# A change to a kernel

A Trainium2 kernel in Tile for eight cores. Each change is traced through the code before it is run; then its result is given, and at the end why.

## The inputs

From the reference program:

~~~python
D_MODEL = 1024
BATCH = 1
SEQ = 2048
DEPTH = 1
DEC_BATCH = 1
DEC_SEQ = 256
PAST_LEN = 128
MIX_WIDTH = D_MODEL
FNET_WIDTH = D_MODEL // 2
FNET_GROUPS = 4
FNET_GROUP_DIM = FNET_WIDTH // FNET_GROUPS
RET_WIDTH = MIX_WIDTH - FNET_WIDTH
RET_HEADS = 4
RET_HEAD_DIM = RET_WIDTH // RET_HEADS
D_FF = 4 * D_MODEL
CHUNK = 128
ROPE_BASE = 10000.0
EPS = 1e-6
N_MOD = 6
IN_WIDTH = FNET_WIDTH + 4 * RET_WIDTH
SPLITS = (FNET_WIDTH, FNET_WIDTH + RET_WIDTH, FNET_WIDTH + 2 * RET_WIDTH, FNET_WIDTH + 3 * RET_WIDTH)
DECAY_OFFSET_FWD = 0.0
DECAY_OFFSET_BWD = 0.5
kernel_name = "hymba_fnet_retnet_adaln_encoder"
_drawn_inputs = setup_float32
def setup_float32(seed: int = 0) -> dict:
    key = jax.random.key(0)
    ks = jax.random.split(key, 16)
    f32 = jnp.float32
    nrm = lambda k, shape, s: jax.random.normal(k, shape, f32) * s
    return {
        "x_prompt": nrm(ks[0], (BATCH, SEQ, D_MODEL), 1.0),
        "x_sample": nrm(ks[1], (DEC_BATCH, DEC_SEQ, D_MODEL), 1.0),
        "c_prompt": nrm(ks[2], (BATCH, D_MODEL), 1.0),
        "c_sample": nrm(ks[3], (DEC_BATCH, D_MODEL), 1.0),
        "ada_w": nrm(ks[4], (DEPTH, D_MODEL, N_MOD * D_MODEL), 0.5 * D_MODEL ** -0.5),
        "ada_b": nrm(ks[5], (DEPTH, N_MOD * D_MODEL), 0.02),
        "norm_mix": 1.0 + nrm(ks[6], (DEPTH, D_MODEL), 0.02),
        "w_in": nrm(ks[7], (DEPTH, D_MODEL, IN_WIDTH), D_MODEL ** -0.5),
        "w_fnet": nrm(ks[8], (DEPTH, FNET_GROUPS, FNET_GROUP_DIM, FNET_GROUP_DIM), FNET_GROUP_DIM ** -0.5),
        "w_out": nrm(ks[9], (DEPTH, MIX_WIDTH, D_MODEL), MIX_WIDTH ** -0.5),
        "norm_mlp": 1.0 + nrm(ks[10], (DEPTH, D_MODEL), 0.02),
        "w_mlp_in": nrm(ks[11], (DEPTH, D_MODEL, D_FF), D_MODEL ** -0.5),
        "w_mlp_out": nrm(ks[12], (DEPTH, D_FF, D_MODEL), D_FF ** -0.5),
        "norm_final": 1.0 + nrm(ks[13], (D_MODEL,), 0.02),
    }
def setup_float32(seed=0):
    import zlib
    import numpy as np
    out = dict(_drawn_inputs(seed))
    spreads = {}
    factors = {'norm_mix': 8.0, 'norm_mlp': 6.355, 'norm_final': 2.75}
    for name, (base, spread) in spreads.items():
        noise = np.random.default_rng([zlib.crc32(name.encode()), seed]).standard_normal(out[name].shape)
        drawn = base * np.exp(spread * noise) if base else spread * noise
        out[name] = __import__('jax').numpy.asarray(drawn.astype(out[name].dtype))
    for name, factor in factors.items():
        out[name] = (out[name] * factor).astype(out[name].dtype)
    return out
def setup_inputs():
    return {k: jnp.asarray(v).astype(jnp.bfloat16) for k, v in setup_float32(0).items()}
~~~

## The kernel

This version passes the check below. Parts that the changes do not touch are left out, as marked.

~~~python
import math
import numpy as np
import ml_dtypes
import concourse.bass as bass
import concourse.tile as tile
from concourse import mybir
from concourse.libnrt import PhysicalAddress, get_dma_mask_from_physical, logical_to_physical_core_id
BF = mybir.dt.bfloat16
F32 = mybir.dt.float32
ACT = mybir.ActivationFunctionType
ALU = mybir.AluOpType
AX = mybir.AxisListType
SP_, SS_ = 2048, 256
D = 1024
EPS = 1e-6
GROUPS = [list(range(8))]
_AX8 = ("core_a", "core_b", "hbm")
def input_shard_spec():
    return {
        "x_sample": (None, _AX8, None),
    }
def _bf(a):
    return np.ascontiguousarray(np.asarray(a, np.float32)).astype(ml_dtypes.bfloat16)
def _tables():
    T = {}
# ... lines 26 to 47 left out
    def rot(pos):
        ang = pos[..., None] * inv
        c, s = np.cos(ang), np.sin(ang)
        return np.stack([np.concatenate([c, c], -1), np.concatenate([-s, s], -1)], -2)
# ... lines 52 to 82 left out
def kernel(tc, ins, outs):
    nc = tc.nc
    T = {k: nc.inline_tensor(v, name="tab_" + k) for k, v in _tables().items()}
    V, S, G, PE = nc.vector, nc.scalar, nc.gpsimd, nc.tensor
    MULT, ADD, SUB = ALU.mult, ALU.add, ALU.subtract
    DEP = mybir.DependencyInfo(mybir.DependencyClass.Sync, mybir.DependencyReason.DATA)
    SCHED = mybir.DependencyInfo(mybir.DependencyClass.NoSync, mybir.DependencyReason.SCHED_ONLY)
    triggers = []
    def exchange(pairs, stream, after=None, **pat):
        outs_ = [o for o, _ in pairs]
        with tc.collective(replica_groups=GROUPS, shared_outs=outs_, sems=1, stream=stream) as cc:
            (recv,) = cc.sems
            inc = 0
            for o, i in pairs:
                inc += cc.remote_dma_broadcast_einops(o, i, remote_sem=recv, **pat)
                if after is not None:
                    tc.add_manual_dep(cc.last_trigger.ins, after.ins.name, DEP)
                if triggers:
                    tc.add_manual_dep(cc.last_trigger.ins, triggers[-1].ins.name, SCHED)
                triggers.append(cc.last_trigger)
            cc.wait_inc(recv, inc, acquire=outs_)
    def route(arm, rank):
        mine = arm.logical % 8
        node = arm.node_id_4
        me = logical_to_physical_core_id(arm.logical, node)
        peer = logical_to_physical_core_id(arm.logical - mine + rank, node)
        pa = PhysicalAddress.from_phys(peer, node_id=node)
        return pa.pnc, pa.rid, get_dma_mask_from_physical(me, peer)
# ... lines 111 to 129 left out
    def load(out, in_, after=None, lag=2):
        d = nc.sync.dma_start(out=out, in_=in_)
        if after is not None:
            tc.add_manual_dep(d.ins, after.ins.name, DEP)
        if len(bulk) >= lag:
            tc.add_manual_dep(d.ins, bulk[-lag].ins.name, DEP)
        bulk.append(d)
        return d
    ORD = {mybir.EngineType.PE, mybir.EngineType.DVE, mybir.EngineType.Activation, mybir.EngineType.SP}
    with (tc.sbuf_pool(name="A", bufs=1) as A, tc.psum_pool(name="ps", bufs=1) as PSP,
          tc.manual_schedule(engines=ORD)):
        def mm(shape=(128, 512), dt=F32):
            return PSP.tile(list(shape), dt, name="mm", tag="mm", bufs=5)
        def trp(shape):
            return PSP.tile(list(shape), BF, name="tr", tag="tr", bufs=2)
        def small(shape):
            return PSP.tile(list(shape), F32, name="sm", tag="sm", bufs=1)
        def sb(name, shape, dt=BF, tag=None, bufs=1):
            return A.tile(list(shape), dt, name=name, tag=tag or name, bufs=bufs)
        def ring(name, shape=(128, 8, 512)):
            return A.tile(list(shape), BF, name=name, tag="w", bufs=11)
        def sl(name):
            return T[name][bass.ds(pid, 1)].squeeze(0)
        adaw = ins["ada_w"][0].rearrange("(k p) n -> p k n", p=128)
        winv = ins["w_in"][0].rearrange("(k p) n -> p k n", p=128)
        adaA = sb("adaA", (128, 8, 256))
        craw = sb("craw", (16, 128))
        xp = sb("xp", (128, 2, 1024), tag="xp")
        xsm = sb("xsm", (32, 1024), tag="xsm")
        identb = sb("identb", (128, 128))
        S.preload_act_table_set("silu_and_others")
        win = [None] * 5
        win[0] = ring("win0")
        S.dma_start(out=win[0][:, 0:8:4, :], in_=winv[:, 0:8:4, 0:512])
        S.dma_start(out=craw[0:8, :], in_=ins["c_prompt"][0].rearrange("(k p) -> k p", p=128))
        S.dma_start(out=craw[8:16, :], in_=ins["c_sample"][0].rearrange("(k p) -> k p", p=128))
        graw = sb("graw", (56, 128))
        graw2 = sb("graw2", (16, 128))
        pid = nc.sync.partition_id()
        G.memset(identb[:], 0.0)
        G.affine_select(out=identb[:], in_=identb[:], compare_op=ALU.not_equal, fill=1.0, base=0,
                        pattern=[[-1, 128]], channel_multiplier=1)
        nc.sync.dma_start(out=adaA[:], in_=adaw[:, :, bass.ds(pid * 256, 256)])
        nc.sync.dma_start(out=xp[:, 0, :], in_=ins["x_prompt"][0][bass.ds(pid * 128, 128), :])
        nc.sync.dma_start(out=xp[:, 1, :], in_=ins["x_prompt"][0][bass.ds(pid * -128 + 1920, 128), :])
        nc.sync.dma_start(out=graw[8:56, :], in_=ins["ada_b"][0].rearrange("(k p) -> k p", p=128))
        nc.sync.dma_start(out=graw[0:8, :], in_=ins["norm_mix"][0].rearrange("(k p) -> k p", p=128))
        nc.sync.dma_start(out=xsm[:], in_=ins["x_sample"][0])
        load(win[0][:, 1:8:4, :], winv[:, 1:8:4, 0:512])
        eps = sb("eps", (128, 1), F32)
        V.memset(eps[:], EPS)
        onesb = sb("onesb", (128, 512))
        V.memset(onesb[:], 1.0)
        cT = sb("cT", (128, 8, 32))
        V.memset(cT[:], 0.0)
        ssq = sb("ssq", (128, 5), F32)
        V.memset(ssq[:], 1.0)
        def warm(n, tag="mm", bufs=5):
            pw = PSP.tile([128, 512], F32, name="pw", tag=tag, bufs=bufs)
            for _ in range(n):
                PE.matmul(pw[:], lhsT=onesb[:, 0:128], rhs=onesb[:], start=True, stop=True)
        warm(8)
        csil = sb("csil", (16, 128))
        junk = sb("junk", (128, 1024), tag="rsq", bufs=2)
        S.activation(csil[:], craw[:], ACT.Silu)
        S.preload_act_table_set("natural_log_exp_and_others")
        pc = trp([128, 16])
        PE.transpose(pc[:], csil[:], identb[0:16, 0:16])
        V.tensor_copy(cT[:, :, 0:2], pc[:].rearrange("p (c k) -> p k c", c=2))
        def mods_mm(wt, Q, nm):
            pm = small([128, 128])
            for k in range(8):
                for q in range(Q):
                    PE.matmul(pm[q * 32:(q + 1) * 32, :], lhsT=cT[:, k, :], rhs=wt[:, k, q * 128:(q + 1) * 128],
                              start=(k == 0), stop=(k == 7), skip_group_check=True)
            mo = sb("mo" + nm, (128, 128))
            last = (S.copy if nm == "B" else V.tensor_copy)(mo[0:32 * Q], pm[0:32 * Q])
            mg = sb("mg" + nm, (Q, 2, 8, 128), tag="st" if nm == "A" else "adaA")
            exchange([(mg[:, c], mo[c:32 * Q:32, :]) for c in range(2)], "m" + nm, repeat="R q f -> S q R f")
            return mg, last
        def mods_t(mg, Q, bT, nm):
            pt = trp([128, 8, 2, Q])
            for r in range(8):
                for c in range(2):
                    PE.transpose(pt[:, r, c, :], mg[:, c, r, :], identb[0:Q, 0:Q])
            mt = sb("mt" + nm, (128, 8 * Q, 2), F32)
            for c in range(2):
                V.tensor_tensor(mt[:, :, c].rearrange("p (r q) -> p r q", r=8), pt[:, :, c, :],
                                bT.rearrange("p (r q) -> p r q", r=8), ADD)
            return mt
        xT = sb("xT", (128, 8, 288))
        hT = sb("hT", (128, 8, 288))
        dg = sb("dg", (128, 2, 128), tag="rt1", bufs=2)
        xns = sb("xns", (32, 1024), tag="xns")
        rawT = []
        def raw_t(t):
            pt = PSP.tile([128, 8, 128], BF, name="rawt", tag="sm", bufs=1) if t else mm((128, 8, 128), BF)
            for k in range(8):
                PE.transpose(pt[:, k, :], xp[:, t, k * 128:(k + 1) * 128], identb[:])
            rawT.append(pt)
        junk2 = sb("junk2", (128, 1024), tag="rsq", bufs=2)
        bia = sb("bia", (128, 2), F32)
        lnv = sb("lnv", (128, 3), F32)
        rstd = sb("rstd", (128, 3), F32)
        def rst(t, P=128):
            S.activation(lnv[0:P, t:t + 1], ssq[0:P, t:t + 1], ACT.Ln, bias=eps[0:P, :], scale=1.0 / D)
            S.activation(rstd[0:P, t:t + 1], lnv[0:P, t:t + 1], ACT.Exp, scale=-0.5)
        mgA, moA = mods_mm(adaA, 2, "A")
        gT = sb("gT", (128, 72), F32)
        for a in (2, 3):
            load(win[0][:, a:8:4, :], winv[:, a:8:4, 0:512], after=moA, lag=9)
        raw_t(0)
        xt_ = [mm((128, 2, 2, 128)) for _ in range(4)]
        warm(2, "tr", 2)
        pg = trp((128, 56))
        PE.transpose(pg[:], graw[:], identb[0:56, 0:56])
        for t in range(2):
            V.scalar_tensor_tensor(junk2[:, 0:512], xp[:, t, 0:512], 1.0, xp[:, t, 0:512], MULT, MULT,
                                   accum_out=ssq[:, t:t + 1])
            S.activation(junk[:, 512:1024], xp[:, t, 512:1024], ACT.Square, accum_out=ssq[:, 3 + t:4 + t])
            S.activation(bia[:, t:t + 1], ssq[:, 3 + t:4 + t], ACT.Identity, bias=eps[:], scale=1.0 / D)
        for t in range(2):
            S.activation(lnv[:, t:t + 1], ssq[:, t:t + 1], ACT.Ln, bias=bia[:, t:t + 1], scale=1.0 / D)
        S.activation(rstd[:, 0:2], lnv[:, 0:2], ACT.Exp, scale=-0.5)
        V.tensor_copy(gT[:, 0:56], pg[:])
        raw_t(1)
        S.copy(xT[:, :, 0:128], rawT[0][:])
        mtA = mods_t(mgA, 2, gT[:, 8:24], "A")
        for t in range(2):
            V.tensor_scalar(dg[:, t, :], identb[:], rstd[:, t:t + 1], None, MULT)
        warm(1, "tr", 2)
        G1 = sb("G1", (128, 8, 2), F32)
        V.scalar_tensor_tensor(G1[:], mtA[:, 8:16, :], 1.0, gT[:, 0:8].unsqueeze(2).to_broadcast([128, 8, 2]), ADD, MULT)
        for b in (0, 2, 1, 3):
            for t in range(2):
                for k in range(2):
                    f0 = (2 * b + k) * 128
                    PE.matmul(xt_[b][:, k, t, :], lhsT=xp[:, t, f0:f0 + 128], rhs=dg[:, t, :], start=True, stop=True)
        def mod1(eng, dst, src, k, c):
            if eng is S:
                S.activation(dst, src, ACT.Identity, bias=mtA[:, k, c:c + 1], scale=G1[:, k, c:c + 1])
            else:
                V.tensor_scalar(dst, src, G1[:, k, c:c + 1], mtA[:, k, c:c + 1], MULT, ADD)
        for k in (0, 4, 1, 5, 2, 6, 3, 7):
            mod1(S if k >= 4 else V, hT[:, k, 0:256], xt_[k // 2][:, k % 2].rearrange("p t i -> p (t i)"), k, 0)
        S.activation(junk[0:32, :], xsm[:], ACT.Square, accum_out=ssq[0:32, 2:3])
        rst(2, 32)
        V.tensor_scalar(xns[:], xsm[:], rstd[0:32, 2:3], None, MULT)
        win1a = []
        def loadw(i, lag=2):
            win[i] = ring(f"win{i}")
            for a in range(2):
                d = load(win[i][:, a * 4:a * 4 + 4, :], winv[:, a * 4:a * 4 + 4, i * 512:(i + 1) * 512],
                         lag=lag if a == 0 else 2)
                if i == 1:
                    win1a.append(d)
        def cst(name, shape, dt=BF, src=None):
            t = sb("c_" + name, shape, dt)
            nc.sync.dma_start(out=t[:], in_=src if src is not None else T[name][:])
            return t
        loadw(2, 4)
        rot = cst("rot", (128, 2, 2, 128), src=sl("rot"))
        rots = cst("rots", (32, 2, 128), src=sl("rots"))
        zeta = cst("zeta", (128, 2, 2, 4), src=sl("zeta"))
        nc.sync.dma_start(out=graw2[0:8, :], in_=ins["norm_mlp"][0].rearrange("(k p) -> k p", p=128))
        nc.sync.dma_start(out=graw2[8:16, :], in_=ins["norm_final"][:].rearrange("(k p) -> k p", p=128))
        zetaf = sb("zetaf", (128, 8), F32)
        V.tensor_copy(zetaf[:].rearrange("p (t h) -> p t h", t=2), zeta[:, :, 1, :])
        loadw(3)
        gam = cst("gam", (128, 1), F32, src=sl("gam"))
        loadw(1)
        cs = cst("cs", (128, 2, 128))
        wf = cst("wf", (128, 4, 128), src=ins["w_fnet"][0].rearrange("g c d -> c g d"))
        loadw(4)
        dft_ = ring("dft", (128, 4096))
        load(dft_[:, 0:1584], sl("dft"))
        dfte = dft_[:, 0:528].rearrange("p (a c f) -> p a c f", a=2, c=4)
        dfto = dft_[:, 528:1584].rearrange("p (c a f) -> p c a f", c=8, a=2)
        mxt = ring("mxt", (128, 4096))
        load(mxt[:, 0:512], T["mask"][:].rearrange("p h i -> p (h i)"))
        load(mxt[:, 512:2560], sl("xi"), lag=3)
        mask = mxt[:, 0:512].rearrange("p (h i) -> p h i", h=4)
        xi = mxt[:, 512:2560].rearrange("p (a h i) -> p a h i", a=2, h=4)
        dfts = cst("dfts", (128, 2, 64), src=sl("dfts"))
        masks = cst("masks", (128, 256), src=sl("masks"))
        adaB = ring("adaB", (128, 8, 512))
        for a in range(2):
            load(adaB[:, a * 4:a * 4 + 4, :], adaw[:, a * 4:a * 4 + 4, bass.ds(pid * 512 + 2048, 512)])
        woutv = ins["w_out"][0].rearrange("(k p) n -> p k n", p=128)
        wout, wout_loads = [], []
        for i in range(2):
            wout.append(ring(f"wout{i}"))
            for a in range(2):
                wout_loads.append((wout[i][:, a * 4:a * 4 + 4, :], woutv[:, a * 4:a * 4 + 4, i * 512:(i + 1) * 512]))
        u = sb("u", (128, 2, 2, 256))
        kr = sb("kr", (128, 2, 512))
        qr = sb("qr", (128, 2, 512), tag="xns")
        v = sb("v", (128, 2, 512), tag="xsm")
        sp = sb("sp", (32, 4, 512))
        def proj(i, t):
            ps = mm()
            for j, k in enumerate((0, 4, 1, 5, 2, 6, 3, 7)):
                PE.matmul(ps[:], lhsT=hT[:, k, t * 128:(t + 1) * 128], rhs=win[i][:, k, :],
                          start=(j == 0), stop=(j == 7))
            return ps
        def rotary(dst, src, cosb, sina, sinb, P, nm, E=V, ops=None):
            t1 = sb("rt1" + nm, (P, 4, 128), tag="rt1", bufs=2)
            t2 = sb("rt2" + nm, (P, 4, 2, 64), tag="rt2", bufs=2)
            s4 = src.rearrange("p (h z d) -> p h z d", h=4, z=2)
            todo = [
                (t1[:], src.rearrange("p (h d) -> p h d", h=4), cosb.unsqueeze(1).to_broadcast([P, 4, 128]), MULT),
                (t2[:, :, 0, :], s4[:, :, 1, :], sina.unsqueeze(1).to_broadcast([P, 4, 64]), MULT),
                (t2[:, :, 1, :], s4[:, :, 0, :], sinb.unsqueeze(1).to_broadcast([P, 4, 64]), MULT),
                (dst, t1[:].rearrange("p h d -> p (h d)"), t2[:].rearrange("p h z d -> p (h z d)"), ADD)]
            for args in todo:
                if ops is None:
                    E.tensor_tensor(*args)
                else:
                    ops.append(lambda args=args: E.tensor_tensor(*args))
        ug = sb("ug", (128, 2, 8, 2, 256), tag="big")
        S.copy(u[:, :, 0, :], proj(0, 0)[:].rearrange("p (z f) -> p z f", z=2))
        S.copy(u[:, :, 1, :], proj(0, 1)[:].rearrange("p (z f) -> p z f", z=2))
        pt2 = trp([128, 8, 32])
        for k in range(8):
            PE.transpose(pt2[:, k, :], xns[:, k * 128:(k + 1) * 128], identb[0:32, 0:32])
        exchange([(ug[:, 0], u[:, 0])], "u0", repeat="R p t f -> S p R t f")
        exchange([(ug[:, 1], u[:, 1])], "u1", after=win1a[0], repeat="R p t f -> S p R t f")
        ue = sb("ue", (128, 2, 8, 256))
        ulo = [ug[:, z, :, 0, :] for z in range(2)]
        uhi = [ug[:, z, 7::-1, 1, :] for z in range(2)]
        def ue_op(z):
            V.tensor_tensor(ue[:, z], ulo[z], uhi[z], ADD)
        uee = [ug[:, z, 0:4, 1, :] for z in range(2)]
        ueo = [ue[:, z, 0:4, :] for z in range(2)]
        def uo_op(z):
            V.tensor_tensor(ulo[z], ulo[z], uhi[z], SUB)
            for c in (0, 2):
                G.tensor_tensor(uee[z][:, c:c + 2], ue[:, z, c:c + 2], ue[:, z, 4 + c:6 + c], ADD)
            for c in (0, 2):
                G.tensor_tensor(ueo[z][:, c:c + 2], ue[:, z, c:c + 2], ue[:, z, 4 + c:6 + c], SUB)
        for k in range(8):
            mod1(V, hT[:, k, 256:288], pt2[:, k, :], k, 1)
        for t in range(2):
            raw = sb(f"rawk{t}", (128, 512), tag="raw", bufs=2)
            S.copy(raw[:], proj(2, t)[:])
            rotary(kr[:, t, :], raw[:], rot[:, t, 0, :], rot[:, t, 1, 0:64], rot[:, t, 1, 64:128], 128, f"k{t}")
            if t == 1:
                S.copy(xT[:, :, 128:256], rawT[1][:])
        pt = trp([128, 8, 32])
        for k in range(8):
            PE.transpose(pt[:, k, :], xsm[:, k * 128:(k + 1) * 128], identb[0:32, 0:32])
# ... lines 381 to 398 left out
        def rotary_ops(t):
            ops = []
            rotary(qr[:, t, :], rawq[t][:], rot[:, t, 0, :], rot[:, t, 1, 0:64], rot[:, t, 1, 64:128], 128, f"q{t}",
                   ops=ops)
            return ops
        def rotary_q(t):
            for op in rotary_ops(t):
                op()
        def qk_t(src):
            pt = trp([128, 4, 2, 128])
            for t in range(2):
                for h in range(4):
                    PE.transpose(pt[:, h, t, :], src[:, t, h * 128:(h + 1) * 128], identb[:])
            return pt
# ... lines 413 to 420 left out
        st = sb("st", (128, 8, 2, 2, 64))
# ... lines 422 to 461 left out
        def sample_t():
            pt = trp([128, 4, 2, 128])
            for jc in range(2):
                for h in range(4):
                    PE.transpose(pt[:, h, jc, :], sgv[:, jc, 1, h * 128:(h + 1) * 128], identb[:])
            S.copy(kTs[:], pt[:])
            pt = trp([128, 4, 32])
            for h in range(4):
                PE.transpose(pt[:, h, :], sp[:, 3, h * 128:(h + 1) * 128], identb[0:32, 0:32])
            S.copy(qTs[:], pt[:])
        cdw = sb("cdw", (128, 3, 4, 128))
        pcd = []
        for i in range(2):
            pcd.append(mm())
            PE.matmul(pcd[i][:], lhsT=cs[:, i, :], rhs=wf[:].rearrange("c g d -> c (g d)"), start=True, stop=True)
        S.preload_act_table_set("silu_and_others")
        pid_a = nc.partition_id(engines=[mybir.EngineType.SP, mybir.EngineType.Activation])
        sgl = sb("sgl", (128, 4, 288))
        for m in range(4):
            ps = mm()
            for k in range(8):
                PE.matmul(ps[:, 0:288], lhsT=win[4][:, k, m * 128:(m + 1) * 128], rhs=hT[:, k, :],
                          start=(k == 0), stop=(k == 7))
            S.activation(sgl[:, m, :], ps[:, 0:288], ACT.Silu)
            if m < 2:
                S.copy(cdw[:, m].rearrange("p g d -> p (g d)"), pcd[m][:])
            if m == 2:
                pqt = qk_t(qr)
                S.copy(qT[:].rearrange("p h (t i) -> p h t i", t=2), pqt[:])
            if m == 2:
                S.activation(cdw[:, 2].rearrange("p g d -> p (g d)"), pcd[1][:], ACT.Copy, scale=-1.0)
        S.preload_act_table_set("natural_log_exp_and_others")
        for i, (o, src) in enumerate(wout_loads):
            load(o, src, after=scan_op if i == 0 else None)
        wmiv = ins["w_mlp_in"][0].rearrange("(k p) n -> p k n", p=128)
        wmov = ins["w_mlp_out"][0].rearrange("(k p) n -> p k n", p=128)
        wmi, wmo = [], []
        for i in range(8):
            wmi.append(ring(f"wmi{i}"))
            load(wmi[i][:], wmiv[:, :, i * 512:(i + 1) * 512])
        for i in range(8):
            wmo.append(ring(f"wmo{i}", (128, 4, 1024)))
            load(wmo[i][:], wmov[:, i * 4:(i + 1) * 4, :])
        mixT = sb("mixT", (128, 8, 288))
        qx = sb("qx", (128, 2, 4, 256), tag="xp")
        for dr in range(2):
            (G if dr else V).tensor_tensor(qx[:, dr], qT[:], xi[:, dr], MULT)
        def rnorm_a(ps, P, nm):
            sq = sb("rsq" + nm, (P, 512), F32, tag="rsq", bufs=2)
            S.activation(sq[:], ps[0:P, :], ACT.Square)
            s1 = sb("rs1" + nm, (P, 4), F32, tag="rs1", bufs=3)
            V.tensor_reduce(s1[:], sq[:].rearrange("p (h e) -> p h e", h=4), AX.X, ADD)
            return ps, P, nm, s1
        def rnorm_b(st_):
            ps, P, nm, s1 = st_
            s2 = sb("rs2" + nm, (P, 4), F32, tag="rs2", bufs=3)
            S.activation(s2[:], s1[:], ACT.Ln, bias=eps[0:P, :], scale=1.0 / 128)
            s3 = sb("rs3" + nm, (P, 4), F32, tag="rs3", bufs=3)
            S.activation(s3[:], s2[:], ACT.Exp, scale=-0.5)
            rn = sb("rn" + nm, (P, 4, 128), tag="rn", bufs=3)
            V.tensor_tensor(rn[:], ps[0:P, :].rearrange("p (h e) -> p h e", h=4),
                            s3[:].unsqueeze(2).to_broadcast([P, 4, 128]), MULT)
            return rn
        PQ = sb("PQ", (128, 2304))
        PQ0, PQ1 = (PQ[:, t * 1024:t * 1024 + 1024].rearrange("p (g z k) -> p g z k", g=4, z=2) for t in range(2))
        PQs = PQ[:, 2048:2304].rearrange("p (g z k) -> p g z k", g=4, z=2)
        def fnet_half(ps, g, par):
            z, f0 = g // 2, g % 2 * 128
            blocks = ps[:, 0:264].rearrange("p (a f) -> p a f", a=4)
            if par:
                for c in range(8):
                    PE.matmul(blocks[:, 1::2, :], lhsT=ulo[z][:, c, f0:f0 + 128], rhs=dfto[:, c],
                              start=(c == 0), stop=(c == 7))
            else:
                for a, src in enumerate((uee, ueo)):
                    for c in range(4):
                        PE.matmul(blocks[:, 2 * a, :], lhsT=src[z][:, c, f0:f0 + 128], rhs=dfte[:, a, c],
                                  start=(c == 0), stop=(c == 3))
        def fnet_evac(ps, g):
            f = ps[:, 0:264].rearrange("p (a z m) -> p z m a", a=4, z=2)
            S.copy(PQ0[:, g].rearrange("p z (m a) -> p z m a", a=4), f[:, :, 0:32, :])
            base = ps[:, 0:264]
            dst = PQ1[:, g].rearrange("p z (n a) -> p z n a", a=4)
            src = bass.AP(base.tensor, base.offset + 229, [list(base.ap[0]), [33, 2], [-1, 32], [-66, 3]])
            V.tensor_copy(dst[:, :, :, 1:4], src)
            src = bass.AP(base.tensor, base.offset + 32, [list(base.ap[0]), [33, 2], [-1, 32]])
            V.tensor_copy(dst[:, :, :, 0], src)
        def fnet_dft(g):
            ps = mm()
            fnet_half(ps, g, 0)
            fnet_half(ps, g, 1)
            fnet_evac(ps, g)
        def fnet_sample():
            ps = mm((128, 4, 2, 32))
            for g in range(4):
                for jc in range(2):
                    PE.matmul(ps[:, g].rearrange("p z k -> p (z k)"), lhsT=sgv[:, jc, 0, g * 128:(g + 1) * 128],
                              rhs=dfts[:, jc, :], start=(jc == 0), stop=(jc == 1))
            S.copy(PQs, ps[:])
        def fnet_w(g):
            ps = mm()
            for lo, hi, src, w in ((0, 128, PQ0, 1), (128, 256, PQ1, 2), (256, 288, PQs, 1)):
                for z in range(2):
                    PE.matmul(ps[:, lo:hi], lhsT=cdw[:, w if z else 0, g, :], rhs=src[:, g, z, :],
                              start=(z == 0), stop=(z == 1))
            S.copy(mixT[:, g, :], ps[:, 0:288])
        sT = sb("sT", (128, 2, 4, 128), tag="u")
        for t in range(2):
            ps = mm((128, 4, 128))
            for h in range(4):
                PE.matmul(ps[:, h, :], lhsT=kT[:, h, t, :], rhs=qT[:, h, t * 128:(t + 1) * 128], start=True, stop=True)
            V.tensor_tensor(sT[:, t], ps[:], mask, MULT)
        def uo_half(g):
            fnet_half(psf[g], g, 1)
            fnet_evac(psf[g], g)
        psf = []
        for g in range(3):
            psf.append(mm())
            fnet_half(psf[g], g, 0)
        sample_t()
        for g in range(3):
            uo_half(g)
        pss = PSP.tile([128, 2, 4, 32], F32, name="pss", tag="tr", bufs=2)
        for jc in range(2):
            for h in range(4):
                PE.matmul(pss[:, jc, h, :], lhsT=kTs[:, h, jc, :], rhs=qTs[:, h, :], start=True, stop=True)
        sTs = sb("sTs", (128, 2, 4, 32))
        V.tensor_tensor(sTs[:], pss[:], masks[:].rearrange("p (a h i) -> p a h i", a=2, h=4), MULT)
        mgB, _ = mods_mm(adaB, 4, "B")
        rns = []
        for t in range(2):
            ps = mm()
            for h in range(4):
                PE.matmul(ps[:, h * 128:(h + 1) * 128], lhsT=sT[:, t, h, :],
                          rhs=v[:, t, h * 128:(h + 1) * 128], start=(h == 0), stop=False, skip_group_check=True)
            for h in range(4):
                for dr in range(2):
                    PE.matmul(ps[:, h * 128:(h + 1) * 128], lhsT=qx[:, dr, h, t * 128:(t + 1) * 128],
                              rhs=pst[:, 2 * h:2 * h + 2, t ^ dr, dr, :], start=False, stop=(dr == 1),
                              skip_group_check=True)
            rns.append(rnorm_a(ps, 128, f"p{t}"))
        rn0 = rnorm_b(rns[0])
        def rn_t(rn, P, lo):
            pt = trp([128, 4, P])
            for h in range(4):
                PE.transpose(pt[:, h, :], rn[:, h, :], identb[0:P, 0:P])
            V.tensor_tensor(mixT[:, 4:8, lo:lo + P], pt[:], sgl[:, :, lo:lo + P], MULT)
        ps = mm()
        for h in range(4):
            for jc in range(2):
                PE.matmul(ps[0:32, h * 128:(h + 1) * 128], lhsT=sTs[:, jc, h, :],
                          rhs=sgv[:, jc, 2, h * 128:(h + 1) * 128], start=(jc == 0), stop=(jc == 1))
        fnet_sample()
        rn1 = rnorm_b(rns[1])
        fnet_dft(3)
        fnet_w(0)
        rn_t(rn0, 128, 0)
        rss = rnorm_a(ps, 32, "s")
        fnet_w(1)
        rn_t(rn1, 128, 128)
        for g in range(2, 4):
            fnet_w(g)
        mtB = mods_t(mgB, 4, gT[:, 24:56], "B")
        gt1, sh2, gt2 = mtB[:, 0:8], mtB[:, 8:16], mtB[:, 24:32]
        G2 = sb("G2", (128, 8, 2), F32)
        V.scalar_tensor_tensor(G2[:], mtB[:, 16:24, :], 1.0, gT[:, 56:64].unsqueeze(2).to_broadcast([128, 8, 2]), ADD, MULT)
        rn2 = rnorm_b(rss)
        gdiag = sb("gdiag", (128, 8, 128), tag="u")
        def parts(lo, hi):
            if lo < 256:
                yield lo, min(hi, 256), 0
            if hi > 256:
                yield max(lo, 256), hi, 1
        def resid(dst, ps, base, gate, m, lo, hi):
            for a, b, c in parts(lo, hi):
                V.scalar_tensor_tensor(dst[:, m, a:b], ps[:, a - lo:b - lo], gate[:, m, c:c + 1], base[:, m, a:b],
                                       MULT, ADD)
        x1T = sb("x1T", (128, 8, 288), tag="hT")
        x2T = sb("x2T", (128, 8, 288), tag="PQ")
        h2T = sb("h2T", (128, 8, 288), tag="ue")
        aT = sb("aT", (128, 32, 288), tag="big")
# ... lines 643 to 645 left out
        def flush(n=99):
            for _ in range(min(n, len(fill))):
                fill.pop(0)()
        def w_out(lo, hi, first=None):
            n = hi - lo
            box, sqs = [], []
            pre = {}
            def some(m, js):
                if m not in pre:
                    pre[m] = mm()
                for j in js:
                    k = korder[j]
                    PE.matmul(pre[m][:, 0:n], lhsT=wout[m // 4][:, k, (m % 4) * 128:(m % 4 + 1) * 128],
                              rhs=mixT[:, k, lo:hi], start=(j == 0), stop=(j == 7))
            for m in range(8):
                some(m, range(8))
                if first and m == 4:
                    first()
                ps = pre[m]
                flush(({1: 2, 2: 1, 3: 2, 4: 2, 5: 2, 6: 2, 7: 2} if lo else {6: 1}).get(m, 0))
                resid(x1T, ps, xT, gt1, m, lo, hi)
                sq = sb(f"sq{lo}{m}", (128, n), tag="sq", bufs=6)
                sqs.append(sq)
                if lo:
                    G.tensor_tensor(sq[:], x1T[:, m, lo:hi], x1T[:, m, lo:hi], MULT)
                else:
                    S.activation(sq[:], x1T[:, m, lo:hi], ACT.Square)
                    for i in range(m - 2, m - 1 if m < 7 else 8):
                        if i > 0 and i % 4:
                            acc = sqs[i // 4 * 4]
                            V.tensor_tensor(acc[:], acc[:], sqs[i][:], ADD)
                def stat(sq=sq if lo else sqs[m // 4 * 4], m=m):
                    if not box:
                        box.append(small([128, n]))
                    PE.matmul(box[0][:], lhsT=onesb[:, 0:128], rhs=sq[:], start=(m == (0 if lo else 3)), stop=(m == 7))
                if lo or m % 4 == 3:
                    fill.append(stat)
            def norm():
                ln = sb(f"ln{lo}", (128, n), F32, tag="ln", bufs=2)
                S.activation(ln[:], box[0][:], ACT.Ln, bias=eps[:], scale=1.0 / D)
                rs = sb(f"rs{lo}", (128, n), tag="rs", bufs=2)
                S.activation(rs[:], ln[:], ACT.Exp, scale=-0.5)
                tmp = sb(f"tmp{lo}", (128, 8, n), tag="s4a")
                box.append(tmp)
                V.tensor_tensor(tmp[:], x1T[:, :, lo:hi], rs[:].unsqueeze(1).to_broadcast([128, 8, n]), MULT)
            def mod(k):
                for a, b, c in parts(lo, hi):
                    if lo == 0 and k % 4 != 2:
                        S.activation(h2T[:, k, a:b], box[1][:, k, a - lo:b - lo], ACT.Identity,
                                     bias=sh2[:, k, c:c + 1], scale=G2[:, k, c:c + 1])
                    else:
                        (G if c else V).tensor_scalar(h2T[:, k, a:b], box[1][:, k, a - lo:b - lo], G2[:, k, c:c + 1],
                                        sh2[:, k, c:c + 1], MULT, ADD)
            fill.append(norm)
            for k in range(8):
                fill.append(lambda k=k: mod(k))
        def mlp_in(lo, hi, m0, m1):
            n = hi - lo
            for m in range(m0, m1):
                ps = mm()
                for k in range(8):
                    PE.matmul(ps[:, 0:n], lhsT=wmi[m // 4][:, k, (m % 4) * 128:(m % 4 + 1) * 128],
                              rhs=h2T[:, k, lo:hi], start=(k == 0), stop=(k == 7))
                rl = sb(f"rl{lo}{m}", (128, n), tag="rl", bufs=3)
                S.activation(rl[:], ps[:, 0:n], ACT.Relu)
                V.tensor_tensor(aT[:, m, lo:hi], rl[:], rl[:], MULT)
                flush(2)
        def mlp_out(lo, hi, nm):
            n = hi - lo
            sqo = sb(f"sqo{nm}", (128, 8, n), tag=("xns", "xsm", "qT")["abc".index(nm)])
            box = []
            def acc(ps, m, k0, k1):
                for k in range(k0, k1):
                    PE.matmul(ps[:, 0:n], lhsT=wmo[k // 4][:, k % 4, m * 128:(m + 1) * 128], rhs=aT[:, k, lo:hi],
                              start=(k == 0), stop=(k == 31))
                    if m == 7 and k == 20:
                        flush(7)
                    if (m, k) == ((1, 8) if nm == "c" else (0, 24)):
                        flush()
            early = {}
            if nm == "a":
                for m in range(2):
                    early[m] = mm()
                    acc(early[m], m, 0, 28)
            for m in range(8):
                ps = early[m] if m in early else mm()
                acc(ps, m, 28 if m in early else 0, 32)
                resid(x2T, ps, x1T, gt2, m, lo, hi)
                V.tensor_tensor(sqo[:, m, :], x2T[:, m, lo:hi], x2T[:, m, lo:hi], MULT)
                def stat(m=m):
                    if m == 0:
                        box.append(small([n, 1]))
                    PE.matmul(box[0][:], lhsT=sqo[:, m, :], rhs=onesb[:, 0:1], start=(m == 0), stop=(m == 7))
                fill.append(stat)
            def part(i, w):
                py = mm((n, w)) if nm == "c" else PSP.tile([n, w], F32, name="py", tag="tr", bufs=2)
                for k in range(w // 128):
                    c = i * (w // 128) + k
                    PE.matmul(py[:, k * 128:(k + 1) * 128], lhsT=x2T[:, c, lo:hi], rhs=gdiag[:, c, :],
                              start=True, stop=True)
                return py
            def fin():
                ln = sb(f"fl{nm}", (n, 1), F32)
                S.activation(ln[:], box[0][:], ACT.Ln, bias=eps[0:n, :], scale=1.0 / D)
                rs = sb(f"fr{nm}", (n, 1), F32)
                S.activation(rs[:], ln[:], ACT.Exp, scale=-0.5)
                y = sb(f"y{nm}", (n, 2, 512), tag={"a": "st", "b": "pso", "c": "kr"}[nm])
                w = 256 if nm == "c" else 512
                yf = y[:].rearrange("p h f -> p (h f)")
                py = [part(i, w) for i in range(1024 // w)]
# ... lines 756 to 760 left out
        def late_t():
            rn_t(rn2, 32, 256)
# ... lines 763 to 796 left out
        def last_store(e0, e1, e2, h):
            hs = slice(h * 512, h * 512 + 512)
            return [e0.dma_start(out=oc[0:7, 112:128, hs], in_=gc[0:112, 0, hs]),
                    e1.dma_start(out=o1[32:128, hs], in_=gc[32:128, 1, hs]),
                    e2.dma_start(out=o1[128:256, hs], in_=gc[:, 2, hs])]
        with tc.If(pid_a == 0):
# ... lines 803 to 811 left out
            for d in own:
                tc.add_manual_dep(d.ins, gbd.ins.name, SCHED)
~~~

## The check

Each version is built for the chip and then run in the instruction-level simulator with its race detector on. The run must end, and the outputs must be finite and agree with the reference within bounds. A version can fail by a data race, a semaphore race, a deadlock, NaN or inf, wrong values, a read of memory that it has not written, or a refusal by the build. The simulator fills memory that was never written with NaN and refuses most reads of bytes that still belong to an earlier tile. Tile gives a tile its slot at its first write; tiles of one tag take their slots in the order in which the code first writes them, while other ready work may be reordered; a deadlock over slots is found when the kernel is built. The race detector takes semaphore waits and drains, with what follows from them, as order. Queue order serves between TensorE's matmuls and transposes, except in the row-tile case below; on another engine it does not order a compute instruction's write after an earlier compute instruction's read, whatever the distance. It also counts as data races, when nothing orders them, two engines on one PSUM bank and 32-partition quadrant, reads included; two matmuls from different row tiles of one tiling mode into one bank and quadrant; and two Pool instructions in which different Q7 cores both read or both write the same 16 partitions, the cores being counted from each operand's start partition. A wait on an engine's compute instruction covers its earlier compute instructions. Most reads of SBUF or PSUM bytes last written under another tensor's name are refused, padding included.

## Change 1, to the kernel above

~~~diff
--- before.py
+++ after.py
@@ -171,11 +171,10 @@
                         pattern=[[-1, 128]], channel_multiplier=1)
         nc.sync.dma_start(out=adaA[:], in_=adaw[:, :, bass.ds(pid * 256, 256)])
         nc.sync.dma_start(out=xp[:, 0, :], in_=ins["x_prompt"][0][bass.ds(pid * 128, 128), :])
-        nc.sync.dma_start(out=xp[:, 1, :], in_=ins["x_prompt"][0][bass.ds(pid * -128 + 1920, 128), :])
         nc.sync.dma_start(out=graw[8:56, :], in_=ins["ada_b"][0].rearrange("(k p) -> k p", p=128))
         nc.sync.dma_start(out=graw[0:8, :], in_=ins["norm_mix"][0].rearrange("(k p) -> k p", p=128))
-        nc.sync.dma_start(out=xsm[:], in_=ins["x_sample"][0])
-        load(win[0][:, 1:8:4, :], winv[:, 1:8:4, 0:512])
+        load(win[0][:, 1:8:4, :], winv[:, 1:8:4, 0:512], lag=9)
+        nc.sync.dma_start(out=xp[:, 1, :], in_=ins["x_prompt"][0][bass.ds(pid * -128 + 1920, 128), :])
         eps = sb("eps", (128, 1), F32)
         V.memset(eps[:], EPS)
         onesb = sb("onesb", (128, 512))
@@ -204,18 +203,16 @@
                               start=(k == 0), stop=(k == 7), skip_group_check=True)
             mo = sb("mo" + nm, (128, 128))
             last = (S.copy if nm == "B" else V.tensor_copy)(mo[0:32 * Q], pm[0:32 * Q])
-            mg = sb("mg" + nm, (Q, 2, 8, 128), tag="st" if nm == "A" else "adaA")
-            exchange([(mg[:, c], mo[c:32 * Q:32, :]) for c in range(2)], "m" + nm, repeat="R q f -> S q R f")
+            mg = sb("mg" + nm, (8 * Q, 2, 128), tag="st" if nm == "A" else "adaA")
+            exchange([(mg[:, c], mo[c:32 * Q:32, :]) for c in range(2)], "m" + nm, repeat="R q f -> S (R q) f")
             return mg, last
         def mods_t(mg, Q, bT, nm):
-            pt = trp([128, 8, 2, Q])
-            for r in range(8):
-                for c in range(2):
-                    PE.transpose(pt[:, r, c, :], mg[:, c, r, :], identb[0:Q, 0:Q])
+            pt = trp([128, 2, 8 * Q])
+            for c in range(2):
+                PE.transpose(pt[:, c, :], mg[:, c, :], identb[0:8 * Q, 0:8 * Q])
             mt = sb("mt" + nm, (128, 8 * Q, 2), F32)
             for c in range(2):
-                V.tensor_tensor(mt[:, :, c].rearrange("p (r q) -> p r q", r=8), pt[:, :, c, :],
-                                bT.rearrange("p (r q) -> p r q", r=8), ADD)
+                V.tensor_tensor(mt[:, :, c], pt[:, c, :], bT, ADD)
             return mt
         xT = sb("xT", (128, 8, 288))
         hT = sb("hT", (128, 8, 288))
@@ -223,12 +220,12 @@
         xns = sb("xns", (32, 1024), tag="xns")
         rawT = []
         def raw_t(t):
-            pt = PSP.tile([128, 8, 128], BF, name="rawt", tag="sm", bufs=1) if t else mm((128, 8, 128), BF)
+            pt = PSP.tile([128, 8, 128], BF, name="rawt", tag="sm", bufs=1) if not t else mm((128, 8, 128), BF)
             for k in range(8):
                 PE.transpose(pt[:, k, :], xp[:, t, k * 128:(k + 1) * 128], identb[:])
             rawT.append(pt)
         junk2 = sb("junk2", (128, 1024), tag="rsq", bufs=2)
-        bia = sb("bia", (128, 2), F32)
+        bia = sb("bia", (128, 1), F32)
         lnv = sb("lnv", (128, 3), F32)
         rstd = sb("rstd", (128, 3), F32)
         def rst(t, P=128):
@@ -238,40 +235,39 @@
         gT = sb("gT", (128, 72), F32)
         for a in (2, 3):
             load(win[0][:, a:8:4, :], winv[:, a:8:4, 0:512], after=moA, lag=9)
+        nc.sync.dma_start(out=xsm[:], in_=ins["x_sample"][0])
         raw_t(0)
-        xt_ = [mm((128, 2, 2, 128)) for _ in range(4)]
-        warm(2, "tr", 2)
+        xt_ = [[mm((128, 4, 128)) for _ in range(2)] for _ in range(2)]
+        warm(1, "tr", 2)
         pg = trp((128, 56))
         PE.transpose(pg[:], graw[:], identb[0:56, 0:56])
-        for t in range(2):
-            V.scalar_tensor_tensor(junk2[:, 0:512], xp[:, t, 0:512], 1.0, xp[:, t, 0:512], MULT, MULT,
-                                   accum_out=ssq[:, t:t + 1])
-            S.activation(junk[:, 512:1024], xp[:, t, 512:1024], ACT.Square, accum_out=ssq[:, 3 + t:4 + t])
-            S.activation(bia[:, t:t + 1], ssq[:, 3 + t:4 + t], ACT.Identity, bias=eps[:], scale=1.0 / D)
-        for t in range(2):
-            S.activation(lnv[:, t:t + 1], ssq[:, t:t + 1], ACT.Ln, bias=bia[:, t:t + 1], scale=1.0 / D)
-        S.activation(rstd[:, 0:2], lnv[:, 0:2], ACT.Exp, scale=-0.5)
+        warm(1, "tr", 2)
+        V.scalar_tensor_tensor(junk2[:, 0:512], xp[:, 0, 0:512], 1.0, xp[:, 0, 0:512], MULT, MULT, accum_out=ssq[:, 0:1])
+        S.activation(junk[:, 512:1024], xp[:, 0, 512:1024], ACT.Square, accum_out=ssq[:, 3:4])
+        S.activation(bia[:], ssq[:, 3:4], ACT.Identity, bias=eps[:], scale=1.0 / D)
+        S.activation(lnv[:, 0:1], ssq[:, 0:1], ACT.Ln, bias=bia[:], scale=1.0 / D)
+        S.activation(rstd[:, 0:1], lnv[:, 0:1], ACT.Exp, scale=-0.5)
         V.tensor_copy(gT[:, 0:56], pg[:])
-        raw_t(1)
-        S.copy(xT[:, :, 0:128], rawT[0][:])
         mtA = mods_t(mgA, 2, gT[:, 8:24], "A")
-        for t in range(2):
-            V.tensor_scalar(dg[:, t, :], identb[:], rstd[:, t:t + 1], None, MULT)
-        warm(1, "tr", 2)
+        V.tensor_scalar(dg[:, 0, :], identb[:], rstd[:, 0:1], None, MULT)
         G1 = sb("G1", (128, 8, 2), F32)
         V.scalar_tensor_tensor(G1[:], mtA[:, 8:16, :], 1.0, gT[:, 0:8].unsqueeze(2).to_broadcast([128, 8, 2]), ADD, MULT)
-        for b in (0, 2, 1, 3):
-            for t in range(2):
-                for k in range(2):
-                    f0 = (2 * b + k) * 128
-                    PE.matmul(xt_[b][:, k, t, :], lhsT=xp[:, t, f0:f0 + 128], rhs=dg[:, t, :], start=True, stop=True)
+        def normed(t):
+            for k in (0, 4, 1, 5, 2, 6, 3, 7):
+                PE.matmul(xt_[t][k // 4][:, k % 4, :], lhsT=xp[:, t, k * 128:(k + 1) * 128], rhs=dg[:, t, :],
+                          start=True, stop=True)
+        normed(0)
         def mod1(eng, dst, src, k, c):
             if eng is S:
                 S.activation(dst, src, ACT.Identity, bias=mtA[:, k, c:c + 1], scale=G1[:, k, c:c + 1])
             else:
                 V.tensor_scalar(dst, src, G1[:, k, c:c + 1], mtA[:, k, c:c + 1], MULT, ADD)
-        for k in (0, 4, 1, 5, 2, 6, 3, 7):
-            mod1(S if k >= 4 else V, hT[:, k, 0:256], xt_[k // 2][:, k % 2].rearrange("p t i -> p (t i)"), k, 0)
+        S.activation(junk[:], xp[:, 1, :], ACT.Square, accum_out=ssq[:, 1:2])
+        rst(1)
+        S.activation(dg[:, 1, :], identb[:], ACT.Copy, scale=rstd[:, 1:2])
+        for t in range(2):
+            for k in (0, 4, 1, 5, 2, 6, 3, 7):
+                mod1(S if t and k >= 4 else V, hT[:, k, t * 128:(t + 1) * 128], xt_[t][k // 4][:, k % 4, :], k, 0)
         S.activation(junk[0:32, :], xsm[:], ACT.Square, accum_out=ssq[0:32, 2:3])
         rst(2, 32)
         V.tensor_scalar(xns[:], xsm[:], rstd[0:32, 2:3], None, MULT)
@@ -280,14 +276,14 @@
             win[i] = ring(f"win{i}")
             for a in range(2):
                 d = load(win[i][:, a * 4:a * 4 + 4, :], winv[:, a * 4:a * 4 + 4, i * 512:(i + 1) * 512],
-                         lag=lag if a == 0 else 2)
+                         lag=lag)
                 if i == 1:
                     win1a.append(d)
         def cst(name, shape, dt=BF, src=None):
             t = sb("c_" + name, shape, dt)
             nc.sync.dma_start(out=t[:], in_=src if src is not None else T[name][:])
             return t
-        loadw(2, 4)
+        loadw(2, 3)
         rot = cst("rot", (128, 2, 2, 128), src=sl("rot"))
         rots = cst("rots", (32, 2, 128), src=sl("rots"))
         zeta = cst("zeta", (128, 2, 2, 4), src=sl("zeta"))
@@ -313,8 +309,8 @@
         dfts = cst("dfts", (128, 2, 64), src=sl("dfts"))
         masks = cst("masks", (128, 256), src=sl("masks"))
         adaB = ring("adaB", (128, 8, 512))
-        for a in range(2):
-            load(adaB[:, a * 4:a * 4 + 4, :], adaw[:, a * 4:a * 4 + 4, bass.ds(pid * 512 + 2048, 512)])
+        adaB_loads = [(adaB[:, a * 4:a * 4 + 4, :], adaw[:, a * 4:a * 4 + 4, bass.ds(pid * 512 + 2048, 512)])
+                      for a in range(2)]
         woutv = ins["w_out"][0].rearrange("(k p) n -> p k n", p=128)
         wout, wout_loads = [], []
         for i in range(2):
@@ -328,7 +324,9 @@
         sp = sb("sp", (32, 4, 512))
         def proj(i, t):
             ps = mm()
-            for j, k in enumerate((0, 4, 1, 5, 2, 6, 3, 7)):
+            for j, k in enumerate((0, 4, 1, 5, 2, 6, 3, 7) if i == 0 else range(8)):
+                if (i, t, j) == (0, 0, 4):
+                    normed(1)
                 PE.matmul(ps[:], lhsT=hT[:, k, t * 128:(t + 1) * 128], rhs=win[i][:, k, :],
                           start=(j == 0), stop=(j == 7))
             return ps
@@ -348,11 +346,13 @@
                     ops.append(lambda args=args: E.tensor_tensor(*args))
         ug = sb("ug", (128, 2, 8, 2, 256), tag="big")
         S.copy(u[:, :, 0, :], proj(0, 0)[:].rearrange("p (z f) -> p z f", z=2))
+        raw_t(1)
+        S.copy(xT[:, :, 0:128], rawT[0][:])
         S.copy(u[:, :, 1, :], proj(0, 1)[:].rearrange("p (z f) -> p z f", z=2))
         pt2 = trp([128, 8, 32])
         for k in range(8):
             PE.transpose(pt2[:, k, :], xns[:, k * 128:(k + 1) * 128], identb[0:32, 0:32])
-        exchange([(ug[:, 0], u[:, 0])], "u0", repeat="R p t f -> S p R t f")
+        exchange([(ug[:, 0], u[:, 0])], "u0", after=win1a[0], repeat="R p t f -> S p R t f")
         exchange([(ug[:, 1], u[:, 1])], "u1", after=win1a[0], repeat="R p t f -> S p R t f")
         ue = sb("ue", (128, 2, 8, 256))
         ulo = [ug[:, z, :, 0, :] for z in range(2)]
@@ -491,7 +491,7 @@
             if m == 2:
                 S.activation(cdw[:, 2].rearrange("p g d -> p (g d)"), pcd[1][:], ACT.Copy, scale=-1.0)
         S.preload_act_table_set("natural_log_exp_and_others")
-        for i, (o, src) in enumerate(wout_loads):
+        for i, (o, src) in enumerate(adaB_loads + wout_loads):
             load(o, src, after=scan_op if i == 0 else None)
         wmiv = ins["w_mlp_in"][0].rearrange("(k p) n -> p k n", p=128)
         wmov = ins["w_mlp_out"][0].rearrange("(k p) n -> p k n", p=128)
@@ -587,7 +587,6 @@
                 PE.matmul(pss[:, jc, h, :], lhsT=kTs[:, h, jc, :], rhs=qTs[:, h, :], start=True, stop=True)
         sTs = sb("sTs", (128, 2, 4, 32))
         V.tensor_tensor(sTs[:], pss[:], masks[:].rearrange("p (a h i) -> p a h i", a=2, h=4), MULT)
-        mgB, _ = mods_mm(adaB, 4, "B")
         rns = []
         for t in range(2):
             ps = mm()
@@ -614,6 +613,7 @@
         fnet_sample()
         rn1 = rnorm_b(rns[1])
         fnet_dft(3)
+        mgB, _ = mods_mm(adaB, 4, "B")
         fnet_w(0)
         rn_t(rn0, 128, 0)
         rss = rnorm_a(ps, 32, "s")
@@ -621,10 +621,13 @@
         rn_t(rn1, 128, 128)
         for g in range(2, 4):
             fnet_w(g)
-        mtB = mods_t(mgB, 4, gT[:, 24:56], "B")
-        gt1, sh2, gt2 = mtB[:, 0:8], mtB[:, 8:16], mtB[:, 24:32]
-        G2 = sb("G2", (128, 8, 2), F32)
-        V.scalar_tensor_tensor(G2[:], mtB[:, 16:24, :], 1.0, gT[:, 56:64].unsqueeze(2).to_broadcast([128, 8, 2]), ADD, MULT)
+        late = {}
+        def mods_b():
+            mtB = mods_t(mgB, 4, gT[:, 24:56], "B")
+            late.update(gt1=mtB[:, 0:8], sh2=mtB[:, 8:16], gt2=mtB[:, 24:32])
+            late["G2"] = sb("G2", (128, 8, 2), F32)
+            V.scalar_tensor_tensor(late["G2"][:], mtB[:, 16:24, :], 1.0,
+                                   gT[:, 56:64].unsqueeze(2).to_broadcast([128, 8, 2]), ADD, MULT)
         rn2 = rnorm_b(rss)
         gdiag = sb("gdiag", (128, 8, 128), tag="u")
         def parts(lo, hi):
@@ -657,8 +660,14 @@
                     k = korder[j]
                     PE.matmul(pre[m][:, 0:n], lhsT=wout[m // 4][:, k, (m % 4) * 128:(m % 4 + 1) * 128],
                               rhs=mixT[:, k, lo:hi], start=(j == 0), stop=(j == 7))
+            if lo == 0:
+                for m in range(2):
+                    some(m, range(8))
+                mods_b()
+            gt1, sh2, G2 = late["gt1"], late["sh2"], late["G2"]
             for m in range(8):
-                some(m, range(8))
+                if m > 1 or lo:
+                    some(m, range(8))
                 if first and m == 4:
                     first()
                 ps = pre[m]
@@ -730,7 +739,7 @@
             for m in range(8):
                 ps = early[m] if m in early else mm()
                 acc(ps, m, 28 if m in early else 0, 32)
-                resid(x2T, ps, x1T, gt2, m, lo, hi)
+                resid(x2T, ps, x1T, late["gt2"], m, lo, hi)
                 V.tensor_tensor(sqo[:, m, :], x2T[:, m, lo:hi], x2T[:, m, lo:hi], MULT)
                 def stat(m=m):
                     if m == 0:
~~~

### Trace

1. Hunks in the order of the diff.
 - Input loads: `xp[:, 1, :]` moves after the second `win[0]` load, which now has `lag=9`; the `xsm` load leaves this place.
 - `mods_mm`/`mods_t`: `mg` becomes `(8 * Q, 2, 128)`, the einops pattern becomes `S (R q) f`, with one transpose per `c`.
 - `raw_t`: `rawT[0]` moves to tag `sm`, `rawT[1]` to `mm`. `bia` shrinks to one column.
 - Normalization: `xt_` becomes `[t][half]` of `(128, 4, 128)`; `normed(t)` writes it; the statistics are split by `t`; the `mod1` loop becomes `t` outer, `k` inner.
 - `loadw` lags; the `adaB` loads are deferred into the `wout` list.
 - `proj` calls `normed(1)` at `(0, 0, 4)`. `raw_t(1)` and the `xT` copy move after `proj(0, 0)`. Exchange `u0` gains `after=win1a[0]`.
 - `mods_mm(adaB)` moves after `fnet_dft(3)`; `mods_b` runs in `w_out(0, ..)`, and gates are read through `late`.

2. Loads. Does any SP load wait on something behind it? `load(win[0][:, 1:8:4, :], ..., lag=9)` meets an empty `bulk`, so no dependency is added. The `a` in (2, 3) loads wait on `moA`, the copy of the ada product, which needs `adaA` and `cT`, neither behind them on SP. `xsm` follows and is first read by the Square on `xsm[:]`, emitted later. No cycle appears here.

3. Modulation gather. For A, Q = 2: `mo[c:64:32, :]` has 2 rows, and 8 ranks give 16 rows, matching `(16, 2, 128)`. Row `R*2 + q` lands in column `R*2 + q` after `PE.transpose(pt[:, c, :], mg[:, c, :], identb[0:16, 0:16])`. The old code gave `(r q)` the same order, as does `bT`. For B, 32 rows and `identb[0:32, 0:32]`. Shapes of the add are `(128, 16)` and `(128, 32)` on all three operands. The index arithmetic agrees.

4. PSUM tags. `rawT[0]` is 8*128*2 = 2048 bytes, one bank, in `sm` after `pm` of A has been copied by `moA`. Its reader `S.copy(xT[:, :, 0:128], rawT[0][:])` comes after `proj(0, 0)`; the next printed `sm` writer is mods B, much later. In `mm`, with five slots, the write order in code is `warm(8)`'s `pw`, then `xt_[0][0]`, `xt_[0][1]`, the `proj(0, 0)` tile, `xt_[1][0]`, `xt_[1][1]`. The first five after `pw` could be live together, and five slots hold them once `pw` is released. Counts alone do not fail.

5. Statistics. `rst(1)` reads `ssq[:, 1:2]`, written by the Square of all 1024 columns of `xp[:, 1, :]`; `bia[:]` serves `t = 0` only. `dg[:, 1, :]` comes from `S.activation(dg[:, 1, :], identb[:], ACT.Copy, scale=rstd[:, 1:2])`; the Trainium skill's ScalarE page allows a per-partition pointer scale. All these bytes are written before `dg[:, 1]` is used.

6. The `mod1` loop against `normed`. Who writes `xt_[1]` before it is read? The lines in code order are:
 - `normed(0)`, whose matmuls write `xt_[0][0]` for k 0..3 and `xt_[0][1]` for k 4..7.
 - `for t in range(2): for k in (0, 4, 1, 5, 2, 6, 3, 7): mod1(...)`.
 - far below, `proj(0, 0)`, where `if (i, t, j) == (0, 0, 4): normed(1)`.
 First trip, t = 0, k = 0: DVE reads `xt_[0][0][:, 0, :]`, written. Last t = 0 trip, k = 7: reads `xt_[0][1][:, 3, :]`, written.
 First t = 1 trip, k = 0: DVE reads `xt_[1][0][:, 0, :]`. No matmul into `xt_[1][0]` has been emitted yet. Next, k = 4: ScalarE reads `xt_[1][1][:, 0, :]`, likewise unwritten. The last, k = 7, reads `xt_[1][1][:, 3, :]`. All eight t = 1 reads precede all eight writes.

7. Does anything else emit the write earlier? `normed` has exactly two call sites, `normed(0)` directly after its definition and `normed(1)` in `proj`. `proj` is defined after the loop, and its first call is `S.copy(u[:, :, 0, :], proj(0, 0)...)`. `mod1` emits its instruction at once, with no lambda or list to postpone it. Dependencies are taken from the code order of accesses, so the later `normed(1)` matmuls are writes after these reads, not their producers. No wait can make the reads see them.

8. What do those reads meet? `xt_[1][0]` and `xt_[1][1]` are fresh tiles from `mm((128, 4, 128))`, and a tile takes its slot at its first write, which is still to come. Whatever bank such a read is resolved to, it holds no bytes of that tile: either never-written PSUM or the remains of another `mm` tile such as `pw`. The result goes into `hT[:, k, 128:256]`, which `proj(0, 1)` consumes. A slot stall or a refusal while building is conceivable in place of a simulator refusal, since a read precedes slot assignment; the printed lines fix only that the read has no prior writer.

9. `proj` with `i == 0`: for j = 0..3 the k values are 0, 4, 1, 5 on `hT[:, k, 0:128]`, available from the t = 0 trips. Interleaved matmuls go to other tiles, hence other banks, so the open group at `ps` keeps its bits. That part holds.

10. Deferred weights. Tag `w` still sees `adaB`, then `wout0`, `wout1`, then `wmi0` as 8th to 11th tiles; first writes keep that order. `after=scan_op` now attaches to the first `adaB` load. `mods_mm(adaB)` comes later in code than these loads. `u0` waiting on `win1a[0]` is fed by SP loads that do not need `u0`.

11. `mods_b` runs after two `w_out` groups, and `late` is filled before `gt1, sh2, G2` are taken when `lo == 0` comes first; the calls of `w_out` are left out. `gt2` is read later through `late`, after that fill.

12. Weighing: steps 2 to 5 and 9 to 11 show nothing failing on the printed lines. Step 6 is certain on every schedule, because it lies in code order, and it is met early, in the first normalization. The forecast is a read of tile memory that was never written, with a build-time refusal or slot deadlock as the less likely form of the same fault.

Verdict before the run: it reads memory that it has not written, or goes out of bounds (chance of passing: 3 in 100).

### Result

The version read memory that it had not written, or went out of bounds.

~~~text
concourse.bass_interp.WorkerFailure: Worker process crashed during simulation: 1 (exit code 1), 2 (exit code 1), 3 (exit code 1), 4 (exit code 1), 5 (exit code 1), 6 (exit code 1), 7 (exit code 1), 8 (exit code 1)
Worker 1 raised RuntimeError: Attempt to read data for psum tensor mm_200 (id: 8) accessed memory that's potentially conflicting with
- pw_134 (line 187, id: 1)
(The other workers' errors are in this exception's `raised`, and on stderr.)
~~~

## Trying a fix

Step 6 found it, and step 8 foresaw the `pw` remains: `mm_200` (id 8) is likely `xt_[1][1]`, read before `normed(1)`; `pw_134` (line 187, id 1) is an earlier `mm` tile, from `warm`. The t = 1 `mod1` calls must follow `normed(1)` in code.

~~~diff
--- before.py
+++ after.py
@@ -266,7 +266,8 @@
         rst(1)
         S.activation(dg[:, 1, :], identb[:], ACT.Copy, scale=rstd[:, 1:2])
-        for t in range(2):
+        def modulated(t):
             for k in (0, 4, 1, 5, 2, 6, 3, 7):
                 mod1(S if t and k >= 4 else V, hT[:, k, t * 128:(t + 1) * 128], xt_[t][k // 4][:, k % 4, :], k, 0)
+        modulated(0)
         S.activation(junk[0:32, :], xsm[:], ACT.Square, accum_out=ssq[0:32, 2:3])
         rst(2, 32)
@@ -328,4 +329,5 @@
                 if (i, t, j) == (0, 0, 4):
                     normed(1)
+                    modulated(1)
                 PE.matmul(ps[:], lhsT=hT[:, k, t * 128:(t + 1) * 128], rhs=win[i][:, k, :],
                           start=(j == 0), stop=(j == 7))
~~~

Each half of `xt_` is now written before it is read, and `hT[:, k, 128:256]` is filled before `proj(0, 1)`. The helper keeps `proj`'s own `k` intact. VectorE now reaches the t = 1 work after `xns` and `zetaf`, whose loads wait on nothing from it. Six `mm` tiles after `pw` share five slots, but `xt_[0]` is released early. The regrouped gather and the late `adaB` product remain untested risks, as do the left-out lines. Chance of passing: 77 in 100.

The patched version passed the check.

The pass confirms that both `xt_[1]` halves are written before their reads; the patched version was not run on a chip. It cures the fault and keeps `normed(1)` interleaved, but gives up emitting the t = 1 modulation ahead of `xns` and `zetaf`. The forecast that their loads wait on nothing from VectorE is false: they queue behind `after=moA`, a `V.tensor_copy`, but an earlier one. No hunk was tested alone.

## Why change 1 failed

What decides the case is code order: a write emitted after a read is no producer of it, and no wait can feed the read. The rule comes from how dependencies are taken from the code, with the stated check refusing bytes of an earlier tile. Before the change, the matmul loop over `(0, 2, 1, 3)` covered both t ahead of the first `mod1`. A chip would be harmed too (not run): by the code, `hT[:, k, 128:256]` would be computed from whatever the bank held.

The trace in hindsight. The forecast of the trace was right. Step 6 decided it, step 7 closed the other route, and step 8 named `pw` as a possible owner of the bytes, which the message bears out. Step 8's doubt about a build refusal or slot stall is settled: the build finished and the simulator refused the read. Step 11 rested on left-out calls of `w_out`, and step 2's empty `bulk` on a left-out definition. The patched version keeps what both steps treat, and it passed.

To carry over. When the producer of a tile is moved into a helper, check for each tile that the call which writes it comes in the code before every read of it, for the last trips of a loop as well as the first. An earlier call of the helper with another argument, as `normed(0)` here, does not serve.
